# Three-layer network: stick-breaking and latent attention, recurrences, feed-forward, retention

A Trainium2 kernel in Tile, and a series of changes to it. Each change is traced through the code, then its result is given.

The kernel carries 512 tokens of 1024 features, kept with features on partitions, through a gated attention and recurrence layer, a feed-forward layer, a latent attention layer and a retention layer. Weights stream in the order of `plan` through two `wraw` buffers and are split into a high and a low F32R half, and `mm3` forms each product from three matmuls into one of eight PSUM banks. Generators in `chains` hold the side work; each `tick()` prepares weights and then advances every chain by one step, so that attention, recurrences and modulation columns are written between the dense products. Working tiles come from tag `t` with 18 slots and tag `s` with 24, and Tile derives all semaphores from the accesses in the order in which the code makes them.

## The inputs

The reference program's inputs, by name, type and shape:

~~~text
x: float32 [1, 512, 1024]
c: float32 [1, 1024]
ada_w: float32 [1, 1024, 6144]
ada_b: float32 [1, 6144]
norm1_g: float32 [1, 1024]
w_in: float32 [1, 1024, 7168]
conv_w: float32 [1, 4, 1024]
conv_b: float32 [1, 1024]
rg_wa: float32 [1, 8, 128, 128]
rg_ba: float32 [1, 1024]
rg_wx: float32 [1, 8, 128, 128]
rg_bx: float32 [1, 1024]
rg_lambda: float32 [1, 1024]
q_norm_g: float32 [1, 128]
k_norm_g: float32 [1, 128]
w_out: float32 [1, 1024, 1024]
norm2_g: float32 [1, 1024]
ffn_up: float32 [1, 1024, 6144]
ffn_conv_w: float32 [1, 3, 6144]
ffn_conv_b: float32 [1, 6144]
ffn_down: float32 [1, 3072, 1024]
positions_2: int32 [1, 512]
a_norm_g_2: float32 [1, 1024]
a_w_in_2: float32 [1, 1024, 3648]
a_q_norm_g_2: float32 [1, 384]
a_w_uq_2: float32 [1, 384, 1536]
a_kv_norm_g_2: float32 [1, 128]
a_w_ukv_2: float32 [1, 128, 2048]
a_pool_w_2: float32 [1, 4, 256, 256]
a_pool_scale_2: float32 [1, 1024]
a_w_out_2: float32 [1, 2048, 1024]
r_norm_g_2: float32 [1, 1024]
r_w_in_2: float32 [1, 1024, 6144]
r_decay_fwd_2: float32 [1, 4]
r_decay_bwd_2: float32 [1, 4]
r_gn_g_2: float32 [1, 2048]
r_w_out_2: float32 [1, 2048, 1024]
final_norm_g_2: float32 [1024]
~~~

## The kernel

This version passes the check below. Parts that the changes do not touch are left out, as marked.

~~~python
import math
from contextlib import ExitStack
import numpy as np
import concourse.bass as bass
import concourse.tile as tile
from concourse import mybir
from concourse._compat import with_exitstack
F32 = mybir.dt.float32
F32R = mybir.dt.float32r
I32 = mybir.dt.int32
AF = mybir.ActivationFunctionType
ALU = mybir.AluOpType
AX = mybir.AxisListType
P = 128
T = 512
D = 1024
KD = D // P
EPS = 1e-6
TWO_PI = 2.0 * math.pi
POOL_W = (2, 4, 8, 16)
HALF = (slice(0, 256), slice(256, 512))
_VECS = [
# ... lines 23 to 27 left out
_VCOL = {}
# ... lines 29 to 35 left out
NVEC = _n
def weight_plan():
    plan = []
    def t(name, c0, r0=0):
        plan.append(("T", name, r0, c0))
    def n4(name, c0, r0):
        plan.append(("N4", name, r0, c0))
    def n2(name, c0, r0):
        plan.append(("N2", name, r0, c0))
# ... lines 45 to 83 left out
    def out_head(h):
        for half in range(2):
            for kk in range(2):
                n2("r_w_out_2", 512 * half, 512 * h + 256 * kk)
# ... lines 88 to 114 left out
def host_arrays(inp):
# ... lines 116 to 158 left out
    for j, (dim, n) in enumerate(((256, 128), (64, 32))):
        e = np.arange(0, dim, 2, dtype=np.float32) / np.float32(dim)
        iv = np.float32(1.0) / (10000.0 ** e.astype(np.float64)).astype(np.float32)
        inv[:, j] = np.tile(iv, P // n)
# ... lines 163 to 174 left out
def kernel_body(ctx: ExitStack, tc: tile.TileContext, io, out, taps=None, upto=9):
    nc = tc.nc
    V, A, G, PE, SY = nc.vector, nc.scalar, nc.gpsimd, nc.tensor, nc.sync
    taps = taps or {}
    plan = weight_plan()
    const = ctx.enter_context(tc.tile_pool(name="const", bufs=1))
    xpool = ctx.enter_context(tc.tile_pool(name="xpool", bufs=1))
    wpool = ctx.enter_context(tc.tile_pool(name="wpool", bufs=1))
    psum = ctx.enter_context(tc.tile_pool(name="psum", bufs=1, space=bass.MemoryType.PSUM))
    def bank(dtype=F32):
        return psum.tile([P, 512], dtype, name="ps", tag="ps", bufs=8)
    pool = ctx.enter_context(tc.tile_pool(name="work", bufs=1))
    def TT(name="t", dtype=F32, n=T):
        return pool.tile([P, n], dtype, name=name, tag="t", bufs=18)
    def S(shape=(P, 2, T), dtype=F32R, name="s"):
        return pool.tile(list(shape), dtype, name=name, tag="s", bufs=24)
    def tt(o, a, b, op, eng=None):
        (eng or V).tensor_tensor(out=o, in0=a, in1=b, op=op)
    def stt(o, a, s, b, op0, op1, eng=None, **kw):
        (eng or V).scalar_tensor_tensor(out=o, in0=a, scalar=s, in1=b, op0=op0, op1=op1, **kw)
    def ts(o, a, s1, op0, s2=None, op1=None, eng=None):
        if op1 is None:
            (eng or V).tensor_scalar(out=o, in0=a, scalar1=s1, scalar2=None, op0=op0)
        else:
            (eng or V).tensor_scalar(out=o, in0=a, scalar1=s1, scalar2=s2, op0=op0, op1=op1)
    tables = {
        AF.Exp: "natural_log_exp_and_others", AF.Ln: "natural_log_exp_and_others",
        AF.Sigmoid: "sigmoid_and_others", AF.Tanh: "sigmoid_and_others",
        AF.Sqrt: "sqrt_and_others", AF.Gelu_apprx_tanh: "gelu_apprx_tanh_and_others",
        AF.Silu: "silu_and_others", AF.Sin: "silu_and_others",
    }
    loaded = [None]
    def act(o, a, func, **kw):
        want = tables.get(func)
        if want not in (None, loaded[0]):
            tc.stamp_issue_order_token(A.preload_act_table_set(want).ins, "tables")
            loaded[0] = want
        i = A.activation(out=o, in_=a, func=func, **kw)
        if want:
            tc.stamp_issue_order_token(i.ins, "tables")
    def asf(x):
        return x.bitcast(F32)
    def split(src, hi, lo):
        act(hi, src, AF.Copy)
        tt(lo, src, asf(hi), ALU.subtract)
    def mm3(ps, l, r, start, stop):
        PE.matmul(ps, l[0], r[0], start=start, stop=False)
        PE.matmul(ps, l[0], r[1], start=False, stop=False)
        PE.matmul(ps, l[1], r[0], start=False, stop=stop)
    RAW, HL = 2, 6
    state = {"dma": 0, "split": 0, "use": 0, "yb": 0}
    raws, halves = {}, {}
    roomy = set(range(len(plan) - 4, len(plan)))
    for first in (("T", "ffn_up", 0, 0), ("T", "a_w_in_2", 0, 0), ("T", "r_w_in_2", 0, 0)):
        roomy |= {plan.index(first) + 1, plan.index(first) + 2}
    def w_dma(upto_block):
        while state["dma"] <= upto_block // 2 and state["dma"] * 2 < len(plan):
            i = state["dma"]
            r = wpool.tile([P, 2, 1024], F32, name="wraw", tag="wraw", bufs=RAW)
            SY.dma_start(out=r, in_=io["ws"][i])
            raws[i] = r
            state["dma"] += 1
    def w_split(upto_block):
        while state["split"] <= upto_block and state["split"] < len(plan):
            i = state["split"]
            w_dma(i)
            src = raws[i // 2][:, i % 2, :]
            if i in roomy:
                hi, lo = S([P, 1024], F32R, "whi"), S([P, 1024], F32R, "wlo")
            else:
                hi = wpool.tile([P, 1024], F32R, name="whi", tag="whl", bufs=HL)
                lo = wpool.tile([P, 1024], F32R, name="wlo", tag="whl", bufs=HL)
            split(src, hi, lo)
            halves[i] = (hi, lo)
            state["split"] += 1
            if i % 2 == 1:
                del raws[i // 2]
    def w_take(kind, name, c0, r0=0):
        i = state["use"]
        assert plan[i] == (kind, name, r0, c0), (i, plan[i], kind, name, r0, c0)
        w_split(i)
        state["use"] += 1
        return halves.pop(i)
    def w_ahead():
        w_split(state["use"] + 1)
        w_dma(state["use"] + 2 * RAW - 1)
    chains = []
    def spawn(gen):
        chains.append(gen)
    def tick():
        w_ahead()
        for g in list(chains):
            try:
                next(g)
            except StopIteration:
                chains.remove(g)
    def run_until(cond):
        n = 0
        while not cond():
            tick()
            n += 1
            assert n < 200 and (chains or cond())
    def drain():
        while chains:
            tick()
    def dense_t(kind, name, c0, rhs, r0=0, nk=8):
        tick()
        w = w_take(kind, name, c0, r0)
        wv = [x.rearrange("p (k c) -> p k c", k=8) for x in w]
        ps = bank()
        for k in range(nk):
            mm3(ps, (wv[0][:, k, :], wv[1][:, k, :]), rhs(k), k == 0, k == nk - 1)
        return ps
    def k8(w):
        v = [x_.rearrange("p (k c) -> p k c", k=8) for x_ in w]
        return lambda k: (v[0][:, k, :], v[1][:, k, :])
    nrm = {}
    def rms_half(c):
        ps = bank()[:, c]
        PE.matmul(ps, ones, nrm["sum"][:, c], start=True, stop=False)
        PE.matmul(ps, ones, nrm["last"][:, c], start=False, stop=True)
        if c is HALF[0]:
            nrm["r"] = TT("rms")
        r = nrm["r"][:, c]
        act(r, ps, AF.Ln, scale=1.0 / D, bias=eps_c)
        act(r, r, AF.Exp, scale=-0.5)
    def close_layer(ws, ns, nk, rhs, gate=None):
        w_split(state["use"] + 2)
        pss = [bank() for _ in ns]
        for c in HALF:
            for i, (n, w, ps) in enumerate(zip(ns, ws, pss)):
                if c is HALF[1] and 2 * i == len(ns):
                    rms_half(HALF[0])
                for k in range(nk):
                    r = rhs(k)
                    mm3(ps[:, c], w(k), (r[0][:, c], r[1][:, c]), k == 0, k == nk - 1)
                residual(n, ps, gate and gate(n), last=True, c=c)
    def open_layer(specs, gain, shift=None):
        hs = [pair_of(S(name="h")) for _ in range(8)]
# ... lines 314 to 324 left out
    ident = const.tile([P, P], F32, name="ident")
    vec = const.tile([P, NVEC], F32, name="vec")
    inv = const.tile([P, 2], F32, name="inv")
    edge = const.tile([P, 64], F32, name="edge")
    ones = const.tile([P, P], F32, name="ones")
    V.memset(ones, 1.0)
    consts = const.tile([P, 4], F32, name="consts")
# ... lines 332 to 334 left out
    mod = const.tile([P, 48], F32, name="mod")
    gmod = const.tile([P, 16], F32, name="gmod")
    ada_b1 = const.tile([P, 8], F32, name="ada_b1")
    ada_s = const.tile([P, 16], F32, name="ada_s")
    c_all = const.tile([P, D], F32, name="c_all")
    gqk = const.tile([P, 1], F32, name="gqk")
    rgc = const.tile([P, 16], F32, name="rgc")
    lam_t = const.tile([P, 8], F32, name="lam_t")
    ldec = const.tile([P, 8], F32, name="ldec")
    ldec_t = const.tile([P, 8], F32, name="ldec_t")
    def vc(name, i=0, n=1):
        c = _VCOL[name] + i
        return vec[:, c:c + n]
    def tap(name, ap):
        if name in taps:
            SY.dma_start(out=taps[name], in_=ap)
    def rms_rows(sq, width):
        ps = bank()
        PE.matmul(ps, ones, sq, start=True, stop=True)
        r = TT("rms")
        act(r, ps, AF.Ln, scale=1.0 / width, bias=eps_c)
        act(r, r, AF.Exp, scale=-0.5)
        return r
    def softplus_neg(o, x, t1, t2):
        act(t1, x, AF.Abs)
        act(t1, t1, AF.Exp, scale=-1.0)
        ts(t2, t1, 1.0, ALU.add)
        ts(o, t2, 1.0, ALU.subtract)
        tt(t1, t1, o, ALU.subtract)
        V.reciprocal(out=o, in_=t2)
        tt(t1, t1, o, ALU.mult)
        act(t2, t2, AF.Ln)
        tt(t1, t1, t2, ALU.add)
        ts(o, x, -1.0, ALU.mult, 0.0, ALU.max)
        tt(o, o, t1, ALU.add)
    def square_sum(acc, src, first):
        if first:
            act(acc, src, AF.Square)
        else:
            sq = TT("sq")
            act(sq, src, AF.Square)
            tt(acc, acc, sq, ALU.add)
    def norm_tile(xk, gain, r, h, shift=None, c=slice(0, T)):
        t = TT("nt")[:, c]
        stt(t, xk[:, c], gain, r[:, c], ALU.mult, ALU.mult)
        if shift is None:
            act(h[0][:, c], t, AF.Copy)
            tt(h[1][:, c], t, asf(h[0][:, c]), ALU.subtract)
        else:
            act(h[0][:, c], t, AF.Identity, bias=shift)
            stt(h[1][:, c], t, shift, asf(h[0][:, c]), ALU.add, ALU.subtract)
    def pair_of(t4):
        return t4[:, 0, :], t4[:, 1, :]
    hA = xpool.tile([P, 4, 2, T], F32R, name="hA", tag="x", bufs=1)
    hB = [S(name="hB") for _ in range(4)]
    def h1(k):
        return pair_of(hA[:, k] if k < 4 else hB[k - 4])
    a0, w0 = {}, {}
    def start_dma(j):
        a0[j] = []
        for e in range(2):
            a_ = S([P, 1024], F32, "a0")
            if j == 0:
                a_ = a_.rearrange("p (q s k) -> p q s k", q=2, s=2)
                for q in range(2):
                    k0 = 512 * e + 256 * q
                    SY.dma_start(out=a_[:, q], in_=io["ada0"][j][:, :, k0:k0 + 256])
            else:
                SY.dma_start(out=a_, in_=io["ada0"][j][:, e, :])
            a0[j].append(a_)
    def start_w0(j):
        w0[j] = S([P, 896], F32, "w0r")
        SY.dma_start(out=w0[j], in_=io["w0"][j])
# ... lines 408 to 425 left out
    def ada_column(a_, k, o):
        stt(a_, a_, 1.0, c_all[:, k], ALU.mult, ALU.mult, accum_out=o)
    def ada_start(j):
        b0 = _VCOL["ada_b"] + j
        if j == 0:
            part = pool.tile([P, 2, 4], F32, name="part", tag="tiny", bufs=8)
# ... lines 432 to 445 left out
    def qk_mm(pss, hk, w, first, last):
        for tb in range(4):
            sl = slice(128 * tb, 128 * tb + 128)
            mm3(pss[tb], (hk[0][:, sl], hk[1][:, sl]), w, first, last)
    def evac_qk(bufs, hp):
        ss = pool.tile([P, 16], F32, name="ssq", tag="tiny", bufs=8)
# ... lines 452 to 479 left out
    def evac_v(bufs, hp):
        for hh in range(2):
            vN[2 * hp + hh] = S([P, 2, 4, 128], F32R, "v")
        for b in range(2):
            src = bufs[b].rearrange("p (t h d) -> p h t d", t=2, h=2)
            for hh in range(2):
                v = vN[2 * hp + hh]
                hi, lo = v[:, 0, 2 * b:2 * b + 2, :], v[:, 1, 2 * b:2 * b + 2, :]
                act(hi, src[:, hh], AF.Copy)
                tt(lo, src[:, hh], asf(hi), ALU.subtract)
# ... lines 490 to 492 left out
    def split_w0(j, low, c=slice(0, 896)):
        if not low:
            if j not in w0s:
                w0s[j] = S([P, 896], F32R, "w0h"), S([P, 896], F32R, "w0l")
            act(w0s[j][0][:, c], w0[j][:, c], AF.Copy)
        else:
            tt(w0s[j][1][:, c], w0[j][:, c], asf(w0s[j][0][:, c]), ALU.subtract)
    def start_squares():
        ps = [bank()[:, :256] for _ in HALF]
        sq = []
        for k in range(8):
            sq.append(TT("sq"))
            act(sq[k], xs[k], AF.Square)
            if k % 2:
                tt(sq[k], sq[k - 1], sq[k], ALU.add)
                for p_, c in zip(ps, HALF):
                    PE.matmul(p_, ones, sq[k][:, c], start=k == 1, stop=k == 7)
        return ps
    def start_rms(ps, c):
        act(r1[:, c], ps, AF.Ln, scale=1.0 / D, bias=eps_c)
        act(r1[:, c], r1[:, c], AF.Exp, scale=-0.5)
    def start_h(j, between=None):
        hi, lo = h1(j)
        g, sh = gmod[:, j:j + 1], mod[:, j:j + 1]
        t = TT("nt")
        stt(t, xs[j], g, r1, ALU.mult, ALU.mult)
        act(hi, t, AF.Identity, bias=sh)
        if between:
            next(between)
        stt(lo, t, sh, asf(hi), ALU.add, ALU.subtract)
        if between:
            next(between)
    order = {mybir.EngineType.Activation, mybir.EngineType.DVE, mybir.EngineType.PE, mybir.EngineType.Pool}
    with tc.manual_schedule(engines=order):
        for i in range(2):
            ps = bank()
            c = slice(512 * i, 512 * i + 512)
            PE.matmul(ps, ones[0:1, :], c_row[:, c], start=True, stop=True)
            V.tensor_copy(c_all[:, c], ps)
        ts(ada_b1, vc("ada_b", 8, 8), 1.0, ALU.add)
        sums, r1 = start_squares(), TT("rms")
        next(ada_start(0))
        hi0, lo0 = h1(0)
        g0, sh0, t0 = gmod[:, 0:1], mod[:, 0:1], TT("nt")
        parts = (slice(0, 512), slice(512, 896))
        for c, wc in zip(HALF, parts):
            start_rms(sums[HALF.index(c)], c)
            stt(t0[:, c], xs[0][:, c], g0, r1[:, c], ALU.mult, ALU.mult)
            split_w0(0, 0, wc)
            act(hi0[:, c], t0[:, c], AF.Identity, bias=sh0)
            split_w0(0, 1, wc)
            stt(lo0[:, c], t0[:, c], sh0, asf(hi0[:, c]), ALU.add, ALU.subtract)
        del sums
        next1 = ada_start(1)
# ... lines 547 to 550 left out
        for j in range(8):
# ... lines 552 to 558 left out
            for i in range(4):
                PE.matmul(pqk[i], h[0][:, tb[i]], wh[:, :512], start=j == 0, stop=False)
                PE.matmul(pqk[i], h[0][:, tb[i]], wl[:, :512], start=False, stop=False)
            for i in range(4):
                PE.matmul(pqk[i], h[1][:, tb[i]], wh[:, :512], start=False, stop=j == 7)
            if j + 1 < 8:
                start_h(j + 1, ada_start(j + 2) if j + 2 < 8 else None)
                if j + 2 < 8:
                    split_w0(j + 2, 0)
                    split_w0(j + 2, 1)
            for i in range(3):
                c = slice(512 + 128 * i, 640 + 128 * i)
                mm3(pxr[i], (wh[:, c], wl[:, c]), h, j == 0, j == 7)
    py0 = pxr.pop()
    w_split(2)
    def decay_rates():
        softplus_neg(rgc[:, 0:8], vc("rg_lambda", 0, 8), lam_t, ldec_t)
        ts(rgc[:, 0:8], rgc[:, 0:8], 8.0, ALU.mult)
        ts(rgc[:, 8:16], rgc[:, 0:8], -1.0, ALU.mult)
    def log_decays():
        dec = vec[:, _VCOL["r_decay_fwd_2"]:_VCOL["r_decay_fwd_2"] + 8]
        softplus_neg(ldec, dec, lam_t, ldec_t)
        ts(ldec, ldec, -1.0, ALU.mult)
    ts(gqk, vc("q_norm_g"), 1.0 / math.sqrt(128.0), ALU.mult)
    tt(gqk, gqk, vc("k_norm_g"), ALU.mult)
    def ada_rest():
        raw = {}
        def fetch(n):
            if n < 32:
                raw[n] = S([P, D], F32, "a1r")
                SY.dma_start(out=raw[n], in_=io["ada1"][n])
        fetch(0)
        for n in range(32):
            fetch(n + 1)
            ada_column(raw.pop(n), slice(0, D), mod[:, 16 + n:17 + n])
            yield
            if n % 3 == 1 and state["yb"] < 6:
                yield
            if n % 8 == 7:
                m8 = mod[:, 9 + n:17 + n]
                tt(m8, m8, vc("ada_b", 9 + n, 8), ALU.add)
        stt(gmod[:, 8:16], mod[:, 32:40], 1.0, vc("norm2_g", 0, 8), ALU.add, ALU.mult)
    yb = {}
    def sb_attention():
        items = [(h, b) for h in range(8) for b in (3, 2, 1, 0)]
        z, e1, at, pts = {}, {}, {}, {}
        done_pt, late = [], []
        def st0(it):
            h, b = it
            n = 128 * (b + 1)
            npad = max(n, 256)
            ps = bank()
            q, k = qT[h], kT[h]
            sl = slice(128 * b, 128 * b + 128)
            mm3(ps[:, :npad], (q[0][:, sl], q[1][:, sl]), (k[0][:, :npad], k[1][:, :npad]), True, True)
            e = TT("e")
            act(e[:, :n], ps[:, :n], AF.Abs)
            act(e[:, :n], e[:, :n], AF.Exp, scale=-1.0)
            act(e[:, :n], e[:, :n], AF.Ln, bias=1.0)
            r = TT("r")
            act(r[:, :n], ps[:, :n], AF.Relu)
            z[it], e1[it] = ps, (e, r)
        def st1(it):
            h, b = it
            n = 128 * (b + 1)
            ps, (e, r) = z.pop(it), e1.pop(it)
# ... lines 625 to 630 left out
            V.tensor_tensor_scan(out=e[rev], data0=e[rev], data1=r[rev], initial=0.0,
                                 op0=ALU.add, op1=ALU.add)
            tt(lb[:, :n], ps[:, :n], e[:, :n], ALU.subtract)
            dg = lb[:, n - 128:n]
            G.affine_select(out=dg, in_=dg, fill=-1e30, **causal)
# ... lines 636 to 638 left out
        def st2(it):
            h, b = it
            nj = 4 if b > 1 else 2
            if b % 2:
                pts[h] = (S([P, nj, 256], F32R, "pth"), S([P, nj, 256], F32R, "ptl"))
                for p_ in pts[h]:
                    G.memset(asf(p_[:, nj - 1, 0:128]), 0.0)
            a_ = at.pop(it)
            ps = bank()
            for jb in range(b + 1):
                PE.transpose(ps[:, 128 * jb:128 * jb + 128], a_[:, 128 * jb:128 * jb + 128], ident)
            src = ps[:, :128 * (b + 1)].rearrange("p (j i) -> p j i", i=128)
            i0 = 128 * (b % 2)
            hi = pts[h][0][:, :b + 1, i0:i0 + 128]
            lo = pts[h][1][:, :b + 1, i0:i0 + 128]
            act(hi, src, AF.Copy)
            tt(lo, src, asf(hi), ALU.subtract)
            if b % 2 == 0:
                done_pt.append((h, b // 2, pts.pop(h)))
        def st3(h, half, pt):
# ... lines 659 to 669 left out
            if h % 2 == 0:
                yb_t[h // 2] = S([P, 2, T], F32, "yb")
            o = yb_t[h // 2][:, h % 2, :]
            act(o, pvs.pop(h), AF.Copy)
            yb[h] = o
            state["yb"] += 1
            del qT[h], kT[h], vN[h]
        pvs = {}
        yb_t = {}
        q1, q2, q3 = [], [], []
        i = 0
        while i < len(items) or q1 or q2 or q3 or done_pt or late:
            pv = late[:]
            late[:] = done_pt
            done_pt.clear()
            n1, n3 = list(q1), list(q3)
            q1, q3, q2 = [], q2, []
            if i < len(items) and items[i][0] in qT and items[i][0] in kT and items[i][0] in vN:
                st0(items[i])
                q1.append(items[i])
# ... lines 690 to 699 left out
    def rg_load(hp):
        r = TT("rgr")
        SY.dma_start(out=r, in_=io["rg"][hp])
        yield
        hi = TT("rgh", F32R)
        lo = TT("rgl", F32R)
        split(r, hi, lo)
        rgw[hp] = (hi.rearrange("p (a h c) -> p a h c", a=2, h=2), lo.rearrange("p (a h c) -> p a h c", a=2, h=2))
    xc, xch, gel, ya = {}, {}, {}, {}
    def evac_xr(m, ps):
        x_ = TT("xc")
        act(x_, ps, AF.Identity, scale=vc("conv_w", 24 + m), bias=vc("conv_b", m))
        for d in (1, 2, 3):
            stt(x_[:, d:], ps[:, :T - d], vc("conv_w", 8 * (3 - d) + m), x_[:, d:], ALU.mult, ALU.add)
        t4 = S([P, 2, T], F32R, "xch")
        split(x_, *pair_of(t4))
        xc[m], xch[m] = x_, pair_of(t4)
    def rglru(hp):
# ... lines 718 to 724 left out
        for m in ms:
            for a_ in range(2):
                ps = bank()
                mm3(ps, (w[0][:, a_, m % 2, :], w[1][:, a_, m % 2, :]), xch[m], True, True)
                o = TT("rgate")
                act(o, ps, AF.Sigmoid, bias=vc("rg_ba" if a_ == 0 else "rg_bx", m))
                (r if a_ == 0 else g)[m] = o
            del xch[m]
# ... lines 733 to 745 left out
        for m in ms:
            stt(th[m], a2[m], 1.0, th[m], ALU.add, ALU.mult)
        for m in ms:
            act(a2[m], th[m], AF.Sqrt)
        yield
        for m in ms:
            tt(g[m], g[m], a2[m], ALU.mult)
            V.tensor_tensor_scan(out=th[m], data0=r[m], data1=g[m], initial=0.0, op0=ALU.mult, op1=ALU.add)
        while any(m not in gel for m in ms):
            yield
        t2 = S([P, 2, T], F32, "ya")
# ... lines 757 to 765 left out
    for hp in range(4):
        spawn(rg_load(hp))
        if hp:
            pqk = [bank() for _ in range(4)]
            for kk in range(4):
                tick()
                w = w_take("QK", "w_in", 256 * hp, 256 * kk)
                wv = [x_.rearrange("p (k c) -> p k c", k=2) for x_ in w]
                for i in range(2):
                    qk_mm(pqk, h1(2 * kk + i), (wv[0][:, i, :], wv[1][:, i, :]),
                          kk == 0 and i == 0, kk == 3 and i == 1)
            spawn(evac_qk(pqk, hp))
            del pqk
        tick()
        ws = [[x_.rearrange("p (k c) -> p k c", k=4) for x_ in
               w_take("N4", "w_in", 4096 + 256 * hp, 512 * half)] for half in range(2)]
        pv = [bank(), bank()]
        for tb in range(4):
            sl = slice(128 * tb, 128 * tb + 128)
            o = pv[tb // 2][:, 256 * (tb % 2):256 * (tb % 2) + 256]
            for k in range(8):
                w = ws[k // 4]
                mm3(o, (h1(k)[0][:, sl], h1(k)[1][:, sl]), (w[0][:, k % 4, :], w[1][:, k % 4, :]), k == 0, k == 7)
            if tb == 2 and hp:
                tick()
        evac_v(pv, hp)
        if hp == 0:
            decay_rates()
        del pv, ws, w
        if hp:
            for m in (2 * hp, 2 * hp + 1):
                ps = dense_t("T", "w_in", 128 * m, h1)
                evac_xr(m, ps)
        spawn(rglru(hp))
        py = [dense_t("T", "w_in", 1024 + 128 * m, h1) if m else py0 for m in (2 * hp, 2 * hp + 1)]
        for m in (2 * hp, 2 * hp + 1):
            g_ = TT("gel")
            act(g_, py[m % 2], AF.Gelu_apprx_tanh)
            gel[m] = g_
        del py
    mix = {}
    for m in range(8):
        run_until(lambda: m in ya)
        pa = dense_t("T", "w_in", 5120 + 128 * m, h1)
        pb = dense_t("T", "w_in", 6144 + 128 * m, h1)
        run_until(lambda: m in yb)
        ga, gb = TT("ga"), TT("gb")
        act(ga, pa, AF.Sigmoid)
        act(gb, pb, AF.Sigmoid)
        tt(ga, ga, ya[m], ALU.mult)
        tt(gb, gb, yb[m], ALU.mult)
        tt(ga, ga, gb, ALU.add)
        t4 = S([P, 2, T], F32R, "mix")
        split(ga, *pair_of(t4))
        mix[m] = pair_of(t4)
        del ya[m], yb[m]
    drain()
    x = xpool.tile([P, 8, T], F32, name="x", tag="x", bufs=1)
    for i in range(4):
        SY.dma_start(out=x[:, 2 * i:2 * i + 2, :], in_=io["xT"][:, 2 * i:2 * i + 2, :])
    def residual(n, ps, gate=None, last=False, c=slice(0, T)):
        xn_ = x[:, n, c]
        if gate is None:
            tt(xn_, ps[:, c], xn_, ALU.add)
        else:
            stt(xn_, ps[:, c], gate, xn_, ALU.mult, ALU.add)
        if last:
            key = "sum" if n == 0 else "last" if n == 7 else "sq"
            if key not in nrm or key == "sq":
                nrm[key] = TT(key)
            sq, acc = nrm[key], nrm["sum"]
            act(sq[:, c], xn_, AF.Square)
            if key == "sq":
                tt(acc[:, c], acc[:, c], sq[:, c], ALU.add)
    for n in range(6):
        ps = dense_t("T", "w_out", 128 * n, lambda k: mix[k])
        residual(n, ps, mod[:, 16 + n:17 + n], last=True)
    tick()
    close_layer([k8(w_take("T", "w_out", 128 * n, 0)) for n in (6, 7)], (6, 7), 8, lambda k: mix[k],
                lambda n: mod[:, 16 + n:17 + n])
    tap("x1", x)
    del mix
    if upto <= 1:
        return
    hs, pss = open_layer([("T", "ffn_up", 0, 0), ("T", "ffn_up", 3072, 0), ("T", "ffn_up", 128, 0)],
                         lambda k: gmod[:, 8 + k:9 + k], lambda k: mod[:, 24 + k:25 + k])
    def conv3(m, ps):
        o = TT("cv")
        act(o, ps, AF.Identity, scale=vc("ffn_conv_w", 96 + m), bias=vc("ffn_conv_b", m))
        for d in (1, 2):
            stt(o[:, d:], ps[:, :T - d], vc("ffn_conv_w", 48 * (2 - d) + m), o[:, d:], ALU.mult, ALU.add)
        return o
    tabs = const.tile([P, 4, T], F32, name="tabs")
    def rope_tables():
        pi = TT("pi", I32)
        SY.dma_start(out=pi, in_=io["pos"].broadcast_to([P, T]))
        yield
        pf = TT("pf")
        V.tensor_copy(pf, pi)
        for j in range(2):
            ang, n_ = TT("ang"), TT("n")
            ts(ang, pf, inv[:, j:j + 1], ALU.mult)
# ... lines 868 to 873 left out
            for c_ in (c1, c2, c3):
                stt(ang, n_, -c_, ang, ALU.mult, ALU.add)
            pi_f = 3.1415925
            ts(ang, ang, -pi_f, ALU.max, pi_f, ALU.min)
# ... lines 878 to 883 left out
    for third in range(3):
        ff = {}
        for i in range(8):
# ... lines 887 to 891 left out
            else:
                psg, psv = dense_t("T", "ffn_up", 128 * m, lambda k: hs[k]), None
            cg = conv3(m, psg)
            act(cg, cg, AF.Gelu_apprx_tanh)
            if psv is None:
                psv = dense_t("T", "ffn_up", 3072 + 128 * m, lambda k: hs[k])
            cv = conv3(24 + m, psv)
            tt(cg, cg, cv, ALU.mult)
            t4 = S(name="ff")
            split(cg, *pair_of(t4))
            ff[i] = pair_of(t4)
        for n in range(8 if third < 2 else 6):
            ps = dense_t("T", "ffn_down", 128 * n, lambda k: ff[k], r0=1024 * third)
            residual(n, ps, mod[:, 40 + n:41 + n], last=third == 2)
    tick()
    close_layer([k8(w_take("T", "ffn_down", 128 * n, 2048)) for n in (6, 7)], (6, 7), 8, lambda k: ff[k],
                lambda n: mod[:, 40 + n:41 + n])
    drain()
    tap("x2", x)
    tap("tabs", tabs)
# ... lines 912 to 914 left out
    def UB(name="ub"):
        return TT(name, n=528)
    hs, pq = open_layer([("T", "a_w_in_2", 128 * i, 0) for i in range(3)], lambda k: vc("a_norm_g_2", k))
    rhs = lambda k: hs[k]
    def lora_norm(pss, gname, width, dst, key):
        acc = TT("lacc")
# ... lines 921 to 927 left out
        yield
        r = rms_rows(acc, width)
        got = []
        for i, t_ in enumerate(raw):
            t4 = S([P, 2, T], F32R, "lat")
            norm_tile(t_, vc(gname, i), r, pair_of(t4))
            got.append(pair_of(t4))
        dst[key] = got
    lat = {}
    spawn(lora_norm(pq, "a_q_norm_g_2", 384, lat, "q"))
    del pq
    spawn(lora_norm([dense_t("T", "a_w_in_2", 384, rhs)], "a_kv_norm_g_2", 128, lat, "kv"))
    cosA, sinA = tabs[:, 2, :], tabs[:, 3, :]
    ps = dense_t("KR", "a_w_in_2", 512, rhs)
    ta, tb_ = TT("ka"), TT("kb")
    tt(ta[0:64], ps[0:64], cosA[0:64], ALU.mult)
    stt(tb_[0:32], ps[64:96], -1.0, sinA[64:96], ALU.mult, ALU.mult)
    tt(tb_[32:64], ps[96:128], sinA[96:128], ALU.mult)
    tt(ta[0:64], ta[0:64], tb_[0:64], ALU.add)
    kr_t = S([P, 2, T], F32R, "krope")
    krh, krl = pair_of(kr_t)
    act(krh[0:64], ta[0:64], AF.Copy)
    tt(krl[0:64], ta[0:64], asf(krh[0:64]), ALU.subtract)
    act(krh[64:128], ta[0:64], AF.Copy)
    del ps
    qn, kn, vv, qr = {}, {}, {}, {}
    ya, silu_a = {}, {}
    def aux(*srcs):
        def new(n, dtype, name):
            return S([P, n], dtype, name) if n > T else TT(name, dtype)
        raw = []
        for src, n in srcs:
            raw.append(new(n, F32, "auxr"))
            SY.dma_start(out=raw[-1], in_=src)
        yield
        yield
        got = []
        for r, (src, n) in zip(raw, srcs):
            hi, lo = new(n, F32R, "auxh"), new(n, F32R, "auxl")
            split(r, hi, lo)
            got.append((hi, lo))
        del raw, r
        yield
        return got
    def mla_rope(half):
        (w,) = yield from aux((io["uqr"][half], 768))
        while "q" not in lat:
            yield
        wv = [x_.rearrange("p (k s c) -> p k s c", k=3, s=2) for x_ in w]
# ... lines 977 to 983 left out
        for s in range(2):
            a_, b_ = TT("ra"), TT("rb")
            tt(a_, ps[s], cosA, ALU.mult)
            tt(b_, ps[1 - s], sinA, ALU.mult)
            tt(a_, a_, b_, ALU.subtract if s == 0 else ALU.add)
            hi, lo = TT("rh", F32R), TT("rl", F32R)
            split(a_, hi, lo)
            parts.append((hi, lo))
        yield
# ... lines 993 to 1001 left out
    def mla_pair(hp):
        wq, wk = yield from aux((io["uqn"][hp], 768), (io["ukv"][hp], 512))
        while "q" not in lat or "kv" not in lat:
            yield
        wqv = [x_.rearrange("p (k h c) -> p k h c", k=3, h=2) for x_ in wq]
        wkv = [x_.rearrange("p (s h c) -> p s h c", s=2, h=2) for x_ in wk]
        ckv = lat["kv"][0]
        for hh in range(2):
# ... lines 1010 to 1013 left out
            t4 = S([P, 2, T], F32R, "qn")
            split(ps, *pair_of(t4))
            qn[h] = pair_of(t4)
            ps = bank()
            mm3(ps, (wkv[0][:, 0, hh, :], wkv[1][:, 0, hh, :]), ckv, True, True)
            t4 = S([P, 2, T], F32R, "kn")
            split(ps, *pair_of(t4))
            kn[h] = pair_of(t4)
            yield
        v = [S([P, 2, 4, 128], F32R, "v") for _ in range(2)]
        wv = [x_[:, 1].rearrange("p h c -> p (h c)") for x_ in wkv]
        for b in range(2):
            ps = bank()
            for i in range(2):
                tb = 2 * b + i
                sl = slice(128 * tb, 128 * tb + 128)
                mm3(ps[:, 256 * i:256 * i + 256], (ckv[0][:, sl], ckv[1][:, sl]), (wv[0], wv[1]), True, True)
            src = ps.rearrange("p (t h d) -> p h t d", t=2, h=2)
            for hh in range(2):
                hi, lo = v[hh][:, 0, 2 * b:2 * b + 2, :], v[hh][:, 1, 2 * b:2 * b + 2, :]
                act(hi, src[:, hh], AF.Copy)
                tt(lo, src[:, hh], asf(hi), ALU.subtract)
        for hh in range(2):
            vv[2 * hp + hh] = v[hh]
    scale_a = 192.0 ** -0.5
    def mla_setup():
        for hp in range(4):
            if hp % 2 == 0:
                yield from mla_rope(hp // 2)
            while len(vv) > 2:
                yield
            yield from mla_pair(hp)
    def mla_attention():
        items = [(h, b) for h in range(8) for b in range(4)]
        prob, pts = {}, {}
        done_pt = []
        def st0(it):
            h, b = it
            ps = bank()
            sl = slice(128 * b, 128 * b + 128)
            q, k, r = qn[h], kn[h], qr[h]
            mm3(ps, (q[0][:, sl], q[1][:, sl]), k, True, False)
            PE.matmul(ps, r[:, sl], krh, start=False, stop=False)
            PE.matmul(ps, r[0:64, sl], krl[0:64], start=False, stop=True)
            st = pool.tile([P, 4], F32, name="st", tag="tiny", bufs=8)
            V.tensor_reduce(out=st[:, 0:1], in_=ps, axis=AX.X, op=ALU.max)
            ts(st[:, 1:2], st[:, 0:1], -scale_a, ALU.mult)
            p_ = TT("prob")
            act(p_, ps, AF.Exp, scale=scale_a, bias=st[:, 1:2], accum_out=st[:, 2:3])
            prob[it] = (p_, st)
        def st1(it):
            p_, st = prob[it]
            V.reciprocal(out=st[:, 3:4], in_=st[:, 2:3])
            ts(p_, p_, st[:, 3:4], ALU.mult)
        def st2(it):
            h, b = it
            if b % 2 == 0:
                pts[h] = (S([P, 4, 256], F32R, "pth"), S([P, 4, 256], F32R, "ptl"))
            p_, _ = prob.pop(it)
            ps = bank()
            for jb in range(4):
                PE.transpose(ps[:, 128 * jb:128 * jb + 128], p_[:, 128 * jb:128 * jb + 128], ident)
            src = ps.rearrange("p (j i) -> p j i", i=128)
            i0 = 128 * (b % 2)
            hi = pts[h][0][:, :, i0:i0 + 128]
            lo = pts[h][1][:, :, i0:i0 + 128]
            act(hi, src, AF.Copy)
            tt(lo, src, asf(hi), ALU.subtract)
            if b % 2:
                done_pt.append((h, b // 2, pts.pop(h)))
        def st3(h, half, pt):
            hi, lo = pt
            if not half:
                pvs[h] = bank()
            ps = pvs[h]
            v = vv[h]
            for jb in range(4):
                mm3(ps[:, 256 * half:256 * half + 256], (v[:, 0, jb, :], v[:, 1, jb, :]),
                    (hi[:, jb, :], lo[:, jb, :]), jb == 0, jb == 3)
            if not half:
                return
            y = TT("ya")
            tt(y, pvs.pop(h), silu_a.pop(h), ALU.mult)
            t4 = S([P, 2, T], F32R, "yah")
            split(y, *pair_of(t4))
            ya[h] = pair_of(t4)
            del qn[h], kn[h], qr[h], vv[h]
        pvs = {}
        q1, q2, q3 = [], [], []
        i = 0
        while i < len(items) or q1 or q2 or q3 or done_pt:
            pv = list(done_pt)
            done_pt.clear()
            n1, n3 = list(q1), list(q3)
            q1, q3, q2 = [], q2, []
            if i < len(items) and items[i][0] in vv and items[i][0] in qr and items[i][0] in silu_a:
                st0(items[i])
                q1.append(items[i])
# ... lines 1112 to 1121 left out
    def evac_u(i, ps):
# ... lines 1123 to 1130 left out
        width = 2
        while width < w:
            n -= width
            tt(src[:, :n], src[:, :n], src[:, width:width + n], ALU.add)
# ... lines 1135 to 1138 left out
        d = TT("pd")
        stt(d, o, 1.0 / w, u[:, 8:520], ALU.mult, ALU.subtract)
        t4 = S([P, 2, T], F32R, "pdh")
        split(d, *pair_of(t4))
        pooled[i] = pair_of(t4)
    yb_raw = {}
# ... lines 1145 to 1166 left out
    def gate_b(m):
        ps = dense_t("T", "a_w_in_2", 2624 + 128 * m, rhs)
        run_until(lambda: m in yb_raw)
        s = TT("gs")
        act(s, ps, AF.Silu)
        tt(s, s, yb_raw.pop(m), ALU.mult)
        t4 = S([P, 2, T], F32R, "yb")
        split(s, *pair_of(t4))
        yb[m] = pair_of(t4)
    def gate_a(m):
        ps = dense_t("T", "a_w_in_2", 1600 + 128 * m, rhs)
        s = TT("sa")
        act(s, ps, AF.Silu)
        silu_a[m] = s
    def k4(r0, n, ys):
        w = w_take("N4", "a_w_out_2", 256 * n, r0)
        v = [x_.rearrange("p (k c) -> p k c", k=4) for x_ in w]
        def tile_of(i):
            c = slice(128 * i, 128 * i + 128)
            return lambda k: (v[0][:, k, c], v[1][:, k, c])
        return tile_of(0), tile_of(1)
    def out_quarter(r0, ys, last=False, slow=0):
        for n in range(2 if last else 4):
            tick()
# ... lines 1191 to 1228 left out
    def x_natural():
        for tb in range(4):
            for half in range(2):
                ps = bank()
                for i in range(4):
                    PE.transpose(ps[:, 128 * i:128 * i + 128],
                                 x[:, 4 * half + i, 128 * tb:128 * tb + 128], ident)
                act(xn[tb][:, half, :], ps, AF.Copy)
            yield
    dcy = {}
    def decay(h):
        d = S([P, 1024], F32, "dec")[:, :896]
        SY.dma_start(out=d, in_=io["dist"])
        yield
        for half in range(2):
            dd, t_ = d[:, 448 * half:448 * half + 448], TT("dect")[:, :448]
            ts(t_, dd, 0.0, ALU.max, ldec[:, h:h + 1], ALU.mult)
            ts(dd, dd, -1.0, ALU.mult, 0.0, ALU.max)
            stt(dd, dd, ldec[:, 4 + h:5 + h], t_, ALU.mult, ALU.add)
        act(d, d, AF.Exp)
        dcy[h] = d
    qs, ks, st, vh, gt, yh = {}, {}, {}, {}, {}, {}
    def rope_pair(p1_, p2_):
        out_ = []
        for a_, b_, op in ((p1_, p2_, ALU.subtract), (p2_, p1_, ALU.add)):
            u, w = TT("ru"), TT("rw")
            tt(u, a_, cosR, ALU.mult)
            tt(w, b_, sinR, ALU.mult)
            tt(u, u, w, op, eng=G)
            t4 = S([P, 2, T], F32R, "rqk")
            split(u, *pair_of(t4))
            out_.append(pair_of(t4))
        return out_
# ... lines 1262 to 1282 left out
    def outputs(h):
# ... lines 1284 to 1287 left out
        def norm(ib):
# ... lines 1289 to 1293 left out
            s6 = pool.tile([P, 12], F32, name="bn", tag="tiny", bufs=8)
# ... lines 1295 to 1301 left out
        def turn(ib):
            o = ons.pop(ib)
            ps = bank()
            for vt in range(4):
                PE.transpose(ps[:, 128 * vt:128 * vt + 128], o[:, 128 * vt:128 * vt + 128], ident)
            y = TT("yt")
            sl = slice(128 * ib, 128 * ib + 128)
            yv, pv = (a_.rearrange("p (v i) -> p v i", i=128) for a_ in (y, ps))
            for e in range(2):
                v2 = slice(2 * e, 2 * e + 2)
                tt(yv[:, v2], pv[:, v2], gt[h][e][:, :, sl], ALU.mult)
                split(yv[:, v2], y4[0][e][:, :, sl], y4[1][e][:, :, sl])
# ... lines 1314 to 1326 left out
        yh[h] = y4
    def out_head(h, final=False):
        run_until(lambda: h in yh)
        y4 = yh.pop(h)
# ... lines 1331 to 1348 left out
    def unit(y4, ws, tb, half):
        ps = bank()
        sl = slice(128 * tb, 128 * tb + 128)
        for k in range(4):
            w = ws[k // 2]
            mm3(ps, tuple(y[k // 2][:, k % 2, sl] for y in y4), (w[0][:, k % 2, :], w[1][:, k % 2, :]), k == 0, k == 3)
        tt(xn[tb][:, half, :], ps, xn[tb][:, half, :], ALU.add)
    def finish(y4, ws, tb, fng):
        s = pool.tile([P, 4], F32, name="fs", tag="tiny", bufs=8)
# ... lines 1358 to 1374 left out
    for h in range(4):
# ... lines 1376 to 1384 left out
        v = xpool.tile([P, 2, 4, T], F32R, name="vR", tag="x", bufs=1)
# ... lines 1386 to 1410 left out
def kernel(**inputs):
# ... lines 1412 to 1415 left out
    io = {
        k: nc.dram_tensor(k, v.shape, mybir.dt.from_np(v.dtype), kind="ExternalInput").ap()
        for k, v in arrays.items()
    }
    out = nc.dram_tensor("out", (T, D), F32, kind="ExternalOutput").ap()
# ... lines 1421 to 1426 left out
~~~

## The check

Each version is built for the chip and then run in the instruction-level simulator with its race detector on. The run must end, and the outputs must be finite and agree with the reference within bounds. A version can fail by a data race (a PSUM bank conflict among them), a semaphore race, a deadlock, NaN or inf, wrong values, a read of memory that it has not written, or a refusal by the build. The simulator fills memory that was never written with NaN and refuses most reads of bytes that still belong to an earlier tile. Tile gives a tile its slot at its first write; tiles of one tag take their slots in the order in which the code first writes them, while other ready work may be reordered; a deadlock over slots is found when the kernel is built.

## Change 1, to the kernel above

~~~diff
--- before.py
+++ after.py
@@ -949,6 +949,7 @@
     act(krh[0:64], ta[0:64], AF.Copy)
     tt(krl[0:64], ta[0:64], asf(krh[0:64]), ALU.subtract)
     act(krh[64:128], ta[0:64], AF.Copy)
+    tt(krl[64:128], ta[0:64], asf(krh[0:64]), ALU.subtract)
     del ps
     qn, kn, vv, qr = {}, {}, {}, {}
     ya, silu_a = {}, {}
@@ -1054,7 +1055,7 @@
             q, k, r = qn[h], kn[h], qr[h]
             mm3(ps, (q[0][:, sl], q[1][:, sl]), k, True, False)
             PE.matmul(ps, r[:, sl], krh, start=False, stop=False)
-            PE.matmul(ps, r[0:64, sl], krl[0:64], start=False, stop=True)
+            PE.matmul(ps, r[:, sl], krl, start=False, stop=True)
             st = pool.tile([P, 4], F32, name="st", tag="tiny", bufs=8)
             V.tensor_reduce(out=st[:, 0:1], in_=ps, axis=AX.X, op=ALU.max)
             ts(st[:, 1:2], st[:, 0:1], -scale_a, ALU.mult)
~~~

The change writes rows 64 to 127 of `krl` with the low part of the rotated key and lets the last score matmul in `st0` of `mla_attention` run over all rows of `r` and `krl`. Two things are to be checked: whether rows 64 to 127 of `qr[h]` hold a part of the query whose product with `krl` belongs in the score, and whether the new `krl` write fills its rows correctly across partitions.

`PE.matmul(ps, r[:, sl], krh, start=False, stop=False)` contracts over 128 partitions. `act(krh[64:128], ta[0:64], AF.Copy)` gives row 64+i of `krh` the same source and conversion as row i, so this matmul multiplies rows i and 64+i of `r` by one high key part. Rows 64 to 127 of `r` are therefore a second addend of the query. The old last matmul gave the low key part only to rows 0 to 63. The new one adds row 64+i times the low part, which is the missing term of (both query parts) times (both key parts). It belongs in the score.

The new `tt` reads `ta[0:64]` and `krh[0:64]`, which both start at partition 0, and writes from partition 64. The Trainium skill's VectorE page asks that two SBUF inputs start in one quadrant; a new output quadrant only makes the instruction wait. Tile orders it after the ACT write of `krh[0:64]`. Row 64+i of `krl` equals row i, and all 128 rows are written before `st0` reads them.

Verdict: it passes the check.

Result: the version passed the check.

## Change 2, on top of change 1

~~~diff
--- before.py
+++ after.py
@@ -222,7 +222,7 @@
         PE.matmul(ps, l[0], r[1], start=False, stop=False)
         PE.matmul(ps, l[1], r[0], start=False, stop=stop)
     RAW, HL = 2, 6
-    state = {"dma": 0, "split": 0, "use": 0, "yb": 0}
+    state = {"dma": 0, "split": 0, "use": 0, "yb": 0, "gates": False, "ada": 0}
     raws, halves = {}, {}
     roomy = set(range(len(plan) - 4, len(plan)))
     for first in (("T", "ffn_up", 0, 0), ("T", "a_w_in_2", 0, 0), ("T", "r_w_in_2", 0, 0)):
@@ -583,6 +583,8 @@
     tt(gqk, gqk, vc("k_norm_g"), ALU.mult)
     def ada_rest():
         raw = {}
+        while not state["gates"]:
+            yield
         def fetch(n):
             if n < 32:
                 raw[n] = S([P, D], F32, "a1r")
@@ -591,13 +593,14 @@
         for n in range(32):
             fetch(n + 1)
             ada_column(raw.pop(n), slice(0, D), mod[:, 16 + n:17 + n])
-            yield
-            if n % 3 == 1 and state["yb"] < 6:
-                yield
             if n % 8 == 7:
                 m8 = mod[:, 9 + n:17 + n]
                 tt(m8, m8, vc("ada_b", 9 + n, 8), ALU.add)
-        stt(gmod[:, 8:16], mod[:, 32:40], 1.0, vc("norm2_g", 0, 8), ALU.add, ALU.mult)
+            if n == 23:
+                stt(gmod[:, 8:16], mod[:, 32:40], 1.0, vc("norm2_g", 0, 8), ALU.add, ALU.mult)
+            state["ada"] = n + 1
+            if n > 2:
+                yield
     yb = {}
     def sb_attention():
         items = [(h, b) for h in range(8) for b in (3, 2, 1, 0)]
@@ -804,6 +807,7 @@
             gel[m] = g_
         del py
     mix = {}
+    state["gates"] = True
     for m in range(8):
         run_until(lambda: m in ya)
         pa = dense_t("T", "w_in", 5120 + 128 * m, h1)
@@ -819,7 +823,7 @@
         split(ga, *pair_of(t4))
         mix[m] = pair_of(t4)
         del ya[m], yb[m]
-    drain()
+    run_until(lambda: state["yb"] == 8 and state["ada"] >= 8)
     x = xpool.tile([P, 8, T], F32, name="x", tag="x", bufs=1)
     for i in range(4):
         SY.dma_start(out=x[:, 2 * i:2 * i + 2, :], in_=io["xT"][:, 2 * i:2 * i + 2, :])
@@ -840,7 +844,7 @@
     for n in range(6):
         ps = dense_t("T", "w_out", 128 * n, lambda k: mix[k])
         residual(n, ps, mod[:, 16 + n:17 + n], last=True)
-    tick()
+    run_until(lambda: state["ada"] >= 24)
     close_layer([k8(w_take("T", "w_out", 128 * n, 0)) for n in (6, 7)], (6, 7), 8, lambda k: mix[k],
                 lambda n: mod[:, 16 + n:17 + n])
     tap("x1", x)
~~~

The change holds `ada_rest` back until `state["gates"]` is set, counts its columns in `state["ada"]`, and replaces a `drain()` and a `tick()` with `run_until` conditions. Two things are to be checked: whether every column of `mod` and `gmod` is final before the code that reads it is written, and whether the tag `s` slots suffice with the `a1r` tiles now alive beside `mix` and the later tiles.

`state["gates"]` is set ahead of the `m` loop, whose 8 passes call `dense_t` twice, and `dense_t` opens with `tick()`. Because of `if n > 2`, the first turn handles columns 0 to 3 and each later turn one, so 16 turns bring the count to at least 19. A group's `ada_b` is added before the count is set: 8 means `mod[:, 16:24]` is final, and 24 means `mod[:, 24:40]` and `gmod[:, 8:16]` are. The two `run_until` calls stand ahead of their reads in `residual` and `open_layer`. The last 8 columns need 8 turns; of the first third's 16 `ffn_up` blocks, three go to `open_layer` and 13 make `dense_t` turns before `ffn_down`. Each column is final when read.

`fetch(n + 1)` precedes `ada_column` of n, so at most two `a1r` tiles await their reader, which needs only the DMA and `c_all`; an `a1r` slot thus comes free without any later tile, in the `m` loop too. At the layer seam tag `s` holds 8 `mix`, 8 `h`, 4 `roomy` halves and 2 `a1r`, 22 of 24. Afterwards `ff` replaces `mix`, and the slots suffice.

Verdict: it passes the check.

Result: the version passed the check.

## Change 3, on top of change 2

~~~diff
--- before.py
+++ after.py
@@ -844,7 +844,7 @@
     for n in range(6):
         ps = dense_t("T", "w_out", 128 * n, lambda k: mix[k])
         residual(n, ps, mod[:, 16 + n:17 + n], last=True)
-    run_until(lambda: state["ada"] >= 24)
+    tick()
     close_layer([k8(w_take("T", "w_out", 128 * n, 0)) for n in (6, 7)], (6, 7), 8, lambda k: mix[k],
                 lambda n: mod[:, 16 + n:17 + n])
     tap("x1", x)
~~~

The change replaces the wait for `state["ada"] >= 24` before the last `close_layer` of the `w_out` product with a single `tick()`. Two things are to be checked: whether `ada_rest` has written `gmod[:, 8:16]` and finished `mod[:, 24:32]` before `open_layer` reads them, and whether the turn that `tick()` always makes leaves slots for the weights that `close_layer` takes.

Each of the 8 passes of the `m` loop calls `dense_t` twice, and every `dense_t` opens with `tick()`. The first turn after `state["gates"]` runs columns 0 to 3, each later one a single column, so 16 turns give a count of at least 19. The six `dense_t` calls for `w_out` make it 25, and the new `tick()` 26. `mod[:, 24:32]` receives `ada_b` at n = 15, and `gmod[:, 8:16]` is written at n = 23, after `mod[:, 32:40]`. All of this is written ahead of `open_layer`, and Tile orders the reads behind it.

With that turn `w_split(state["use"] + 1)` has split the blocks for n = 6 and 7, the first of them one turn earlier, into four of the six `whl` slots; the earlier halves already have their matmuls. `close_layer` finds both split, and its `w_split(state["use"] + 2)` puts the first `ffn_up` block into the last two. The next two blocks are in `roomy` and take four slots of tag `s`. With 8 `mix`, 8 `h` and 2 `a1r` that makes 22 of 24, so nothing waits in a circle.

Verdict: it passes the check.

Result: the version passed the check.

## Change 4, on top of change 2

~~~diff
--- before.py
+++ after.py
@@ -222,7 +222,7 @@
         PE.matmul(ps, l[0], r[1], start=False, stop=False)
         PE.matmul(ps, l[1], r[0], start=False, stop=stop)
     RAW, HL = 2, 6
-    state = {"dma": 0, "split": 0, "use": 0, "yb": 0, "gates": False, "ada": 0}
+    state = {"dma": 0, "split": 0, "use": 0, "yb": 0}
     raws, halves = {}, {}
     roomy = set(range(len(plan) - 4, len(plan)))
     for first in (("T", "ffn_up", 0, 0), ("T", "a_w_in_2", 0, 0), ("T", "r_w_in_2", 0, 0)):
@@ -583,8 +583,6 @@
     tt(gqk, gqk, vc("k_norm_g"), ALU.mult)
     def ada_rest():
         raw = {}
-        while not state["gates"]:
-            yield
         def fetch(n):
             if n < 32:
                 raw[n] = S([P, D], F32, "a1r")
@@ -593,6 +591,9 @@
         for n in range(32):
             fetch(n + 1)
             ada_column(raw.pop(n), slice(0, D), mod[:, 16 + n:17 + n])
+            yield
+            if n % 3 == 1 and state["yb"] < 6:
+                yield
             if n % 8 == 7:
                 m8 = mod[:, 9 + n:17 + n]
                 tt(m8, m8, vc("ada_b", 9 + n, 8), ALU.add)
@@ -823,7 +824,7 @@
         split(ga, *pair_of(t4))
         mix[m] = pair_of(t4)
         del ya[m], yb[m]
-    run_until(lambda: state["yb"] == 8 and state["ada"] >= 8)
+    drain()
     x = xpool.tile([P, 8, T], F32, name="x", tag="x", bufs=1)
     for i in range(4):
         SY.dma_start(out=x[:, 2 * i:2 * i + 2, :], in_=io["xT"][:, 2 * i:2 * i + 2, :])
@@ -953,7 +954,6 @@
     act(krh[0:64], ta[0:64], AF.Copy)
     tt(krl[0:64], ta[0:64], asf(krh[0:64]), ALU.subtract)
     act(krh[64:128], ta[0:64], AF.Copy)
-    tt(krl[64:128], ta[0:64], asf(krh[0:64]), ALU.subtract)
     del ps
     qn, kn, vv, qr = {}, {}, {}, {}
     ya, silu_a = {}, {}
~~~

The change starts `ada_rest` without the gate and with its earlier yields, restores `drain()` before `x`, drops two initial entries of `state`, and deletes the write to `krl[64:128]`. Two things are to be checked: whether `state["ada"]` exists and has reached 24 when the remaining `run_until` reads it, and whether every row of `krl` that the score matmul reads has been written.

`state["gates"] = True` still stands ahead of the `m` loop, and `ada_rest` itself executes `state["ada"] = n + 1`, so both keys arise without initial entries. `drain()` turns until `chains` is empty, which means that `ada_rest` has passed n = 31. The count is then 32, and `run_until(lambda: state["ada"] >= 24)` returns without a turn. This place holds.

`kr_t` is one tile of tag `s`, with `krh` as its first half and `krl` as its second. The only remaining writer of `krl` is `tt(krl[0:64], ta[0:64], asf(krh[0:64]), ALU.subtract)`; `act(krh[64:128], ta[0:64], AF.Copy)` writes into the other half of the tile. In `st0`, `PE.matmul(ps, r[:, sl], krl, start=False, stop=True)` contracts over all 128 rows.

Rows 64 to 127 of `krl` thus have a reader and no writer. The 24 slots of tag `s` have by then served earlier tiles, such as the `h` tiles of `open_layer`, and those bytes still belong to the slot's earlier tile. The first score item reads them. On a chip, leftover data times query rows would enter the score.

Verdict: it reads memory that it has not written, or goes out of bounds.

Result: the version read memory that it had not written, or went out of bounds.

~~~text
RuntimeError: Attempt to read data for sbuf tensor krope_7386 (id: 907) accessed memory that's potentially conflicting with
  - h_4300 (line 190, id: 575)
~~~

## Change 5, on top of change 2

~~~diff
--- before.py
+++ after.py
@@ -593,6 +593,9 @@
         for n in range(32):
             fetch(n + 1)
             ada_column(raw.pop(n), slice(0, D), mod[:, 16 + n:17 + n])
+            yield
+            if n % 3 == 1 and state["yb"] < 6:
+                yield
             if n % 8 == 7:
                 m8 = mod[:, 9 + n:17 + n]
                 tt(m8, m8, vc("ada_b", 9 + n, 8), ALU.add)
~~~

The change adds a yield, and a second conditional one, between `ada_column` and the bias addition in `ada_rest`, beside the yield at the loop's end. Two things are to be checked: whether `mod[:, 40:48]` is complete with `ada_b` before the first `ffn_down` call of `residual` reads it, and whether both `run_until` conditions on `state["ada"]` are still met within their bound of 200 turns.

With the new yield a column above 2 costs two turns: one runs `ada_column`, the next adds the bias when `n % 8 == 7`, sets the count and yields. The 22 `dense_t` turns of the `m` loop and `w_out` bring the count no further than 12, and 24 takes at least 45 turns, so `run_until(lambda: state["ada"] >= 24)` turns by itself and stops at the turn that sets 24; call it T. `state["yb"]` is 8, so the conditional yield is off. Columns 24 to 31 then need 16 turns, and `tt(m8, m8, ...)` on `mod[:, 40:48]` is written in turn T+16.

`close_layer` has already split the three blocks that `open_layer` names, which call for no turn. After T come 13 `dense_t` turns for the `ffn_up` blocks that `open_layer` does not name, and the `tick()` of the first `ffn_down` block is turn T+14. `residual` for n = 0 and n = 1 is written at T+14 and T+15. Tile keeps those reads ahead of the later addition, so both use a gate without `ada_b`.

The second place holds: a column takes at most three turns, so 24 columns stay under 200. The first third's contribution to two tiles of `x` is scaled wrongly.

Verdict: it gives wrong values.

Result: the version gave wrong values.

~~~text
output 0 (1, 512, 1024): relative error 3.203e-02 (under 2e-2 is asked for); farthest at (0, 84, 956): 1.9369702339172363 for 2.31252384185791
~~~

## Change 6, on top of change 2

~~~diff
--- before.py
+++ after.py
@@ -953,7 +953,6 @@
     act(krh[0:64], ta[0:64], AF.Copy)
     tt(krl[0:64], ta[0:64], asf(krh[0:64]), ALU.subtract)
     act(krh[64:128], ta[0:64], AF.Copy)
-    tt(krl[64:128], ta[0:64], asf(krh[0:64]), ALU.subtract)
     del ps
     qn, kn, vv, qr = {}, {}, {}, {}
     ya, silu_a = {}, {}
~~~

The change deletes the subtraction that writes `krl[64:128]` and leaves the score matmul of `mla_attention` on `r[:, sl]` and the whole of `krl`. Two things are to be checked: whether every row of `krl` that this matmul reads has been written earlier, and whether the product of rows 64 to 127 adds to `ps` only what the score should contain.

`kr_t = S([P, 2, T], F32R, "krope")` takes one of the 24 slots of tag `s`, and `pair_of` makes `krh` its first 512 columns and `krl` its second. Three writes remain: `act(krh[0:64], ...)`, `tt(krl[0:64], ...)` and `act(krh[64:128], ...)`. They cover `krh` on 128 partitions and `krl` on 64. In `st0`, the matmul of `r[:, sl]` with `krh` therefore finds every row written. The next one, `PE.matmul(ps, r[:, sl], krl, start=False, stop=True)`, streams 128 rows of `krl`, and rows 64 to 127 have no writer. A reused slot keeps in those bytes what an earlier tile left, for example an `h` tile of `open_layer`, and they still count as that tile's. The read is refused at the first item of `mla_attention`.

For the second place, the contraction adds row 64+i of `r` times row 64+i of `krl` to `ps`. Only the low key part would belong there, and the bytes are another tensor's data. The score would take in foreign products on a chip as well, so this is not a matter of the simulator's rule alone.

Verdict: it reads memory that it has not written, or goes out of bounds.

Result: the version read memory that it had not written, or went out of bounds.

~~~text
RuntimeError: Attempt to read data for sbuf tensor krope_7386 (id: 907) accessed memory that's potentially conflicting with
  - h_4280 (line 190, id: 569)
~~~
